# A change to a kernel

A Trainium2 kernel in Tile. Each change is traced through the code before it is run; then its result is given, and at the end why.

## The inputs

From the reference program:

~~~python
D_MODEL = 2048
BATCH = 1
SEQ = 512
DEPTH = 1
CHUNK = 64
PLE_DIM = 256
EPS = 1e-6
ATT_HEAD_DIM = 64
ATT_WIDTH = D_MODEL // 2
ATT_HEADS = ATT_WIDTH // ATT_HEAD_DIM
BAND_CHUNKS = 9
MAX_REL_DIST = 256
GLA_HEADS = 4
GLA_WIDTH = D_MODEL // 2
GLA_DV = GLA_WIDTH // GLA_HEADS
GLA_KEY_WIDTH = GLA_WIDTH // 2
GLA_DK = GLA_KEY_WIDTH // GLA_HEADS
GLA_GATE_RANK = 16
GLA_GATE_TAU = 16.0
MIX_WIDTH = ATT_WIDTH + GLA_WIDTH
IN_SPLITS = (ATT_WIDTH, ATT_WIDTH, ATT_WIDTH,
             GLA_KEY_WIDTH, GLA_KEY_WIDTH,
             GLA_WIDTH, GLA_WIDTH,
             GLA_GATE_RANK)
IN_PROJ_WIDTH = sum(IN_SPLITS)
D_FF = 5632
CONV_WIDTH = 3
kernel_name = "hybrid_chunked_attn_gla_convffn_ple"
_drawn_inputs = setup_inputs
def setup_inputs(seed: int = 0) -> dict:
    key = jax.random.key(seed)
    ks = jax.random.split(key, 20)
    f32 = jnp.float32
    def nrm(k, shape, scale):
        return jax.random.normal(k, shape, f32) * scale
    def gain(k, shape):
        return 1.0 + 0.05 * jax.random.normal(k, shape, f32)
    return {
        "x": nrm(ks[0], (BATCH, SEQ, D_MODEL), 1.0),
        "p": nrm(ks[1], (DEPTH, BATCH, SEQ, PLE_DIM), 1.0),
        "norm_mix_w": gain(ks[2], (DEPTH, D_MODEL)),
        "w_in": nrm(ks[3], (DEPTH, D_MODEL, IN_PROJ_WIDTH), D_MODEL ** -0.5),
        "att_rel_bias": nrm(ks[4], (DEPTH, ATT_HEADS, 2 * MAX_REL_DIST + 1), 0.3),
        "w_gla_gate_up": nrm(ks[5], (DEPTH, GLA_GATE_RANK, GLA_KEY_WIDTH), GLA_GATE_RANK ** -0.5),
        "b_gla_gate": nrm(ks[6], (DEPTH, GLA_KEY_WIDTH), 0.5),
        "gla_norm_w": gain(ks[7], (DEPTH, GLA_DV)),
        "w_out": nrm(ks[8], (DEPTH, MIX_WIDTH, D_MODEL), MIX_WIDTH ** -0.5),
        "norm_ffn_w": gain(ks[9], (DEPTH, D_MODEL)),
        "w_ffn_up": nrm(ks[10], (DEPTH, D_MODEL, 2 * D_FF), D_MODEL ** -0.5),
        "w_ffn_conv": nrm(ks[11], (DEPTH, CONV_WIDTH, 2 * D_FF), CONV_WIDTH ** -0.5),
        "b_ffn_conv": nrm(ks[12], (DEPTH, 2 * D_FF), 0.02),
        "w_ffn_down": nrm(ks[13], (DEPTH, D_FF, D_MODEL), D_FF ** -0.5),
        "norm_ple_w": gain(ks[14], (DEPTH, D_MODEL)),
        "w_ple_gate": nrm(ks[15], (DEPTH, D_MODEL, D_MODEL), D_MODEL ** -0.5),
        "w_ple_proj": nrm(ks[16], (DEPTH, PLE_DIM, D_MODEL), PLE_DIM ** -0.5),
        "final_norm_w": gain(ks[17], (D_MODEL,)),
    }
def setup_inputs(seed=0):
    import zlib
    import numpy as np
    out = dict(_drawn_inputs(seed))
    spreads = {}
    factors = {'gla_norm_w': 2.707, 'b_ffn_conv': 4.21, 'norm_ple_w': 21.289, 'att_rel_bias': 3.219}
    for name, (base, spread) in spreads.items():
        noise = np.random.default_rng([zlib.crc32(name.encode()), seed]).standard_normal(out[name].shape)
        drawn = base * np.exp(spread * noise) if base else spread * noise
        out[name] = __import__('jax').numpy.asarray(drawn.astype(out[name].dtype))
    for name, factor in factors.items():
        out[name] = (out[name] * factor).astype(out[name].dtype)
    return out
~~~

## The kernel

This version passes the check below. Parts that the changes do not touch are left out, as marked.

~~~python
from contextlib import ExitStack
import concourse.bass as bass
import concourse.tile as tile
from concourse import mybir
from concourse.masks import make_identity
from concourse._compat import with_exitstack
F32 = mybir.dt.float32
F32R = mybir.dt.float32r
I32 = mybir.dt.int32
AF = mybir.ActivationFunctionType
ALU = mybir.AluOpType
P = 128
T = 512
# ... lines 14 to 25 left out
PRODUCTS = {"P1": ("L11", "R11", "A"), "P2": ("L12", "R21", "B"), "P6": ("S2", "N2", "A"), "P5": ("S1", "N1", "C"),
            "P7": ("S3", "T3", "A"), "P3": ("S4", "R22", "C"), "P4": ("L22", "T4", "A"),
            "PP": ("L11", None, None)}
PRODUCT_OPERANDS = ("R11", "R21", "N2", "N1", "T3", "R22", "T4")
PLAIN = ("P1", "P2", "P6", "P5", "P7", "P3", "P4")
HALVES = ("P1", "P2", "P6", "P7", "P4", "P5", "P3")
RINGS = {"wr": ("r0", "r1", "r2")}
FRONT_RINGS = {"u": ("u0", "u1"), "c": ("c0",), "x": ("r6",)}
BACK_RINGS = {"u": ("u2", "u3", "u0", "u1"), "c": ("c1", "c2", "c0"), "x": ("x0", "x1")}
PAIR_TAGS = ("r3", "r4", "r5", "r6", "r7", "u0", "u1", "c0")
LATE = ("c1", "x0", "x1", "u2", "u3", "c2", "r8")
@with_exitstack
def encoder_block(ctx: ExitStack, tc: tile.TileContext, A, out):
    nc = tc.nc
    PSUM = bass.MemoryType.PSUM
    cp = ctx.enter_context(tc.tile_pool(name="const", bufs=1))
    tp = ctx.enter_context(tc.tile_pool(name="tmp", bufs=1))
    pg = ctx.enter_context(tc.tile_pool(name="pages", bufs=1))
    dp = ctx.enter_context(tc.tile_pool(name="dram", bufs=1, space=bass.MemoryType.DRAM))
    hp = ctx.enter_context(tc.tile_pool(name="h", bufs=1))
    pctx = ExitStack()
    pm = pctx.enter_context(tc.tile_pool(name="pm", bufs=4, space=PSUM))
    pa = pctx.enter_context(tc.tile_pool(name="pa", bufs=4, space=PSUM))
    class InOrder:
        def __init__(self, engine):
            self.engine, self.on = engine, False
        def __getattr__(self, name):
            f = getattr(self.engine, name)
            def call(*args, **kw):
                ins = f(*args, **kw)
                if self.on:
                    tc.keep_in_program_order(ins)
                return ins
            return call
    vec, act, ten = InOrder(nc.vector), InOrder(nc.scalar), InOrder(nc.tensor)
    syn, pool = InOrder(nc.sync), InOrder(nc.gpsimd)
    def in_order(on, loads=False):
        for e in (vec, act, ten):
            e.on = on
        syn.on = pool.on = loads
    ident = cp.tile([P, P], F32, name="ident")
    make_identity(nc, ident)
    ones = cp.tile([P, P], F32, name="ones")
    nc.gpsimd.memset(ones, 1.0)
    epst = cp.tile([P, 1], F32, name="epst")
# ... lines 71 to 77 stand in the diff
    rtok = cp.tile([P, TT], F32, name="rtok")
    cw = cp.tile([P, 2 * FB, 4], F32, name="cw")
    counts = {}
    rings = dict(RINGS)
    def use_rings(new):
        rings.update(new)
        for ring in new:
            counts[ring] = 0
    def page(ring, name, dt=F32, shape=(P, 1024)):
        tags = rings[ring]
        i = counts.get(ring, 0)
        counts[ring] = i + 1
        tag = tags[i % len(tags)]
        return page_pool(tag).tile(list(shape), dt, tag=tag, name=name)
    late = []
    def page_pool(tag):
        return late[0] if tag in LATE else pg
    aux = [lambda name: pa.tile([P, T], F32, tag="aux", name=name)]
    def psum_mm(name):
        return pm.tile([P, T], F32, tag="mm", name=name)
    def psum_aux(name):
        return aux[0](name)
    chores, hold = [], [1]
    def weight_pages(shift=72):
        i = counts.get("w", 0)
        counts["w"] = i + 1
        o = i % 3 * 1024 + shift
        return w_all[:, o:o + 1024], w_all[:, 3136 + o:4160 + o]
    def wtile(src, name, parts=1, between=None):
        n = src.shape[1]
        raw = page("wr", name + "_r")
        hi, lo = weight_pages()
        w = n // parts
        for i in range(parts):
            if i and between is not None:
                between()
            c = slice(i * w, (i + 1) * w)
            syn.dma_start(raw[:, c], src[:, c])
            if i == 0 and between is not None:
                vec.tensor_copy(hi[:, c], raw[:, c])
            else:
                act.activation(hi[:, c], raw[:, c], AF.Copy)
            vec.tensor_tensor(lo[:, c], raw[:, c], hi[:, c].bitcast(F32), ALU.subtract)
        for _ in range(hold[0]):
# ... lines 122 to 128 left out
    def proj(po, srcs, acts, name, order=None):
# ... lines 130 to 132 left out
        tiles = {}
        for i, kt in enumerate(order):
            h = kt // per
            if h not in tiles:
                tiles[h] = srcs[h] if isinstance(srcs[h], tuple) else wtile(srcs[h], f"{name}_{h}")
            hi, lo = tiles[h]
            o = (kt % per) * P
            mm3(po, hi[:, o:o + P], lo[:, o:o + P], acts[kt], i == 0, i == nk - 1)
    def split(dst, src):
        nc.scalar.activation(dst[:, 0, :], src, AF.Copy)
        nc.vector.tensor_tensor(dst[:, 1, :], src, dst[:, 0, :].bitcast(F32), ALU.subtract)
    def split_scaled(dst, src, col):
        nc.scalar.activation(dst[:, 0, :], src, AF.Copy, scale=col)
        nc.vector.scalar_tensor_tensor(dst[:, 1, :], src, col, dst[:, 0, :].bitcast(F32), ALU.mult, ALU.subtract)
    def sq_acc(src, first, cl=slice(0, T)):
        if first:
            act.activation(acc[:, cl], src, AF.Square)
        else:
            s = tp.tile([P, T], F32, tag="sq", name="sq")[:, cl]
            act.activation(s, src, AF.Square)
            vec.tensor_tensor(acc[:, cl], acc[:, cl], s, ALU.add)
    def rstd_tok(parts, n, dst):
        nt = parts[0].shape[1] // P
        ms = psum_aux("ms")
        for t in range(nt):
            for i, sumsq in enumerate(parts):
                ten.matmul(ms[:, t:t + 1], sumsq[:, t * P:(t + 1) * P], ones[:, 0:1],
                                 start=i == 0, stop=i == len(parts) - 1)
        w = tp.tile([P, 4 * TT], F32, tag="tok", name="tok", bufs=2)
        a, y, t = w[:, 0:nt], w[:, TT:TT + nt], w[:, 2 * TT:2 * TT + nt]
        vec.tensor_scalar(a, ms[:, 0:nt], 1.0 / n, EPS, ALU.mult, ALU.add)
        act.activation(y, a, AF.Sqrt)
        vec.reciprocal(y, y)
        vec.tensor_tensor(t, y, y, ALU.mult)
        vec.scalar_tensor_tensor(t, t, -0.5, a, ALU.mult, ALU.mult)
        vec.scalar_tensor_tensor(dst, t, 1.5, y, ALU.add, ALU.mult)
    def spread_root(pb, rt):
        for t in range(rt.shape[1]):
            ten.matmul(pb[:, t * P:(t + 1) * P], rt[:, t:t + 1].broadcast_to([P, P]), ident, start=True, stop=True)
    def rstd_bc(rt):
        nt = rt.shape[1]
        pb = psum_aux("pb")[:, :nt * P]
        spread_root(pb, rt)
        return pb
    def rstd_wide(ones_r, parts, n, dst, a):
        c = parts[0].shape[1]
        ms = psum_aux("msw")[:, :c]
        for i, q in enumerate(parts):
            ten.matmul(ms, ones_r, q, start=i == 0, stop=i == len(parts) - 1)
        act.activation(dst, ms, AF.Ln, scale=1.0 / n, bias=epst)
        t = tp.tile([P, T], F32, tag="dg", name="nwt")[:, :c]
        vec.tensor_scalar(a, ms, 1.0 / n, EPS, ALU.mult, ALU.add)
        act.activation(dst, dst, AF.Exp, scale=-0.5)
        vec.tensor_tensor(t, dst, dst, ALU.mult)
        vec.scalar_tensor_tensor(t, t, -0.5, a, ALU.mult, ALU.mult)
        vec.scalar_tensor_tensor(dst, t, 1.5, dst, ALU.add, ALU.mult)
    w_all = hp.tile([P, 6 * 1024 + 136], F32R, name="w")
    h_all = hp.tile([P, 8 * 2048], F32R, name="h1")
    def h_view(kt):
        return h_all[:, 1024 * kt:1024 * kt + 1024].rearrange("p (h t) -> p h t", h=2)
    pairs = [pg.tile([P, 2, T], F32, tag=t, name=f"pair_{t}") for t in PAIR_TAGS]
    def xslot(i, name):
        return pairs[i % 8][:, i // 8, :]
    cols = cp.tile([P, 4 * KD + 6], F32, name="cols")
    nmix, nffn, nple, nfin = (cols[:, i * KD:(i + 1) * KD] for i in range(4))
    bgate = cols[:, 4 * KD:4 * KD + 4]
    gnw = cols[:, 4 * KD + 4:4 * KD + 6]
    h1 = []
    first = xslot(0, "x0_0")
    nc.scalar.dma_start(cols, A["cols"])
# ... lines 203 to 213 stand in the diff
        h1.append(h)
        return xt
    def first_values(src, second):
        ps = [psum_mm(f"v0_{t}") for t in range(TT)]
        for kp in range(KD // 2):
            if kp == 4:
                gate_weights()
            xs = []
            if kp > 0:
                xs.append(load_input(2 * kp))
            hi, lo = wtile(src[0, kp], f"wv0_{kp}", 2 if kp < 2 else 1,
                           (lambda: xs.append(load_input(0))) if kp == 0 else None)
            xs.append(load_input(2 * kp + 1))
            sq_acc(xs[0], kp == 0)
            sq_acc(xs[1], False)
            if kp == KD // 2 - 1:
                in_order(True)
                for j in range(4):
                    value_sum_begin("S1", j)
                first_stats()
            values_page(ps, hi, lo, kp)
        next(second)
        values_out(ps, 0, [gt(f"t{t}") for t in range(TT)])
    def values_page(ps, hi, lo, kp):
        for j in range(2):
            kt = 2 * kp + j
# ... lines 240 to 246 stand in the diff
        for t in ts:
            act.activation(tiles[t], ps[t], AF.Copy, scale=rtok[:, t:t + 1])
            pool.dma_start(vgd[2 * c:2 * c + 2, :, t].rearrange("h p v -> p h v"),
                                tiles[t].rearrange("p (h v) -> p h v", h=2))
    def first_stats():
        rstd_tok([acc], D, rtok)
        gate_rank()
        act.activation(rb, rstd_bc(rtok), AF.Copy)
        gate_rank_sum()
    xa = []
    def scratch(name, shape):
        return dp.tile(list(shape), F32, name=name)
    def operand_scratch(name, kb):
        n = (min(4, kb), kb - 4)
        return {(op, g): dp.tile([P, n[g] * 256], F32, name=f"{name}_{op}{g}") for op in OPS for g in range(2)}
    def store_operand(xd, op, k, src):
        c = k % 4 * 256
        nc.sync.dma_start(xd[op, k // 4][:, c:c + 256], src)
    def store_pair(xd, k, a, b, t=None):
        t = (page("x", "tp") if t is None else t).rearrange("p (o t) -> p o t", o=4)
        a0, a1, b0, b1 = a[:, 0:256], a[:, 256:512], b[:, 0:256], b[:, 256:512]
        ops = dict(R11=a0, R21=b0, R22=b1, N1=t[:, 0, :], T3=t[:, 1, :], N2=t[:, 2, :], T4=t[:, 3, :])
        def store(*names):
            for op in names if xd else ():
                store_operand(xd, op, k, ops[op])
        store("R11", "R21", "R22")
        vec.tensor_tensor(ops["N1"], a0, a1, ALU.subtract)
        store("N1")
        vec.tensor_tensor(ops["T3"], b1, a1, ALU.subtract)
        store("T3")
        vec.scalar_tensor_tensor(ops["N2"], ops["N1"], -1.0, b1, ALU.mult, ALU.subtract)
        store("N2")
        vec.scalar_tensor_tensor(ops["T4"], ops["N2"], -1.0, b0, ALU.mult, ALU.subtract)
        store("T4")
        return ops
    H_TAGS = [(op, g) for g in range(2) for op in ("N1", "T3", "T4", "R22")]
    def xtile(op, g, name, dt=F32R):
        if (op, g) not in H_TAGS:
            return xa[0].tile([P, 2, 1024], dt, tag=f"{op}{g}", name=name)
        c = 2048 * H_TAGS.index((op, g))
        return h_all[:, c:c + 2048].rearrange("p (h n) -> p h n", h=2)
    mixd = operand_scratch("mix", 8)
# ... lines 289 to 291 left out
    def aux_bank(name):
        nbank[0] += 1
        return pp_.tile([P, T], F32, tag=aux_tags[nbank[0] % len(aux_tags)], name=name)
    class Stage:
        def __init__(self, name, units, kb, xd, weights, after, sums, edge, last=PLAIN, begin=None, begin_at=0,
# ... lines 297 to 302 left out
            n = len(units)
            how = [ends[0] or edge] * 2 + [sums] * (n - 4) + [ends[1] or edge] * 2
            self.units = [Unit(self, u, last if i >= n - 2 else PLAIN, how[i])
                          for i, u in enumerate(units)]
            for i in range(n):
                self.units[i].pos = i
            if single:
                self.groups = [[u] for u in self.units]
                return
            self.units[0].first = True
            for i in range(2):
                self.units[i].head = i
                self.units[n - 2 + i].last = i
            self.groups = [self.units[:2]] + [[u] for u in self.units[2:-2]] + [self.units[-2:]]
# ... lines 317 to 320 left out
        def load(self, op, g):
            w = self.n[g] * 256
            t = xtile(op, g, f"{self.name}_{op}{g}")
            self.x[op, g] = t
            load = nc.sync.dma_start(t[:, 1, :w].bitcast(F32), self.xd[op, g][:, :w])
            if self is wo and op == "N2":
# ... lines 327 to 330 left out
        def split_page(self, op, g):
            t = self.x[op, g] = xtile(op, g, f"{self.name}_{op}{g}")
            act.activation(t[:, 0], self.page, AF.Copy)
            vec.tensor_tensor(t[:, 1], self.page, t[:, 0].bitcast(F32), ALU.subtract)
        def split(self, op, g, body=True, tails=(0, 1)):
# ... lines 336 to 338 left out
            if body:
                act.activation(t[:, 0, :w], raw.bitcast(F32), AF.Copy)
                vec.tensor_tensor(raw, raw.bitcast(F32), t[:, 0, :w].bitcast(F32), ALU.subtract)
            if self.chained and g == 1:
                for i in tails:
                    c, src = slice(512 + 256 * i, 768 + 256 * i), self.tail[i][op]
                    act.activation(t[:, 0, c], src, AF.Copy)
# ... lines 346 to 349 left out
    class Unit:
        def __init__(self, stage, u, order, sums):
# ... lines 352 to 365 left out
            self.left = dict(A=4, B=1, C=2)
# ... lines 367 to 400 left out
    def sum_begin(unit, name):
        q = {"S1": "L21", "S3": "L21", "S2": "L11", "S4": "L12"}[name]
        sumd[unit, name] = scratch(f"{unit.stage.name}{unit.u}_{name}", (P, 1152))[:, :unit.stage.kb * P]
# ... lines 404 to 408 left out
    def sum_chores(units):
        todo = [(u, name) for u in units for name in ("S1", "S3", "S2", "S4")]
# ... lines 411 to 450 left out
    def prep_high(i, own=None):
# ... lines 452 to 459 left out
        if i + 1 < len(steps):
            nxt, p = steps[i + 1]
            q = PRODUCTS[p][0]
            if (nxt is unit or nxt.paired) and (q != "S4" or "P6" in nxt.w) and (unit, q) != (front.units[6], "S2"):
# ... lines 464 to 466 left out
        key = name
        if unit.sums != "memory":
            key = {"S4": "S2"}.get(name, "L21" if name == "S3" and unit.sums != "dma" else name)
        raw = unit.w[key]
        hi, lo = own or weight_pages(places.get(i, 24))
        act.activation(hi[:, :n], raw[:, :n], AF.Copy)
        unit.w[prod] = hi, lo
        return unit, key, hi[:, :n], lo[:, :n], raw[:, :n]
    def prep_low(p):
        if p:
            unit, key, hi, lo, raw = p
            vec.tensor_tensor(lo, raw, hi.bitcast(F32), ALU.subtract)
            used(unit, key)
    banks = [f"b{i}" for i in range(3)]
    def bank(name):
        tag = banks.pop(0)
        return tag, pp_.tile([P, T], F32, tag=tag, name=name)
    def product(unit, prod, at=None, between=None):
        if prod == "PP":
            return embedding(unit)
        _, op, b = PRODUCTS[prod]
# ... lines 488 to 492 left out
        st = unit.stage
        kb = st.kb
        for p in range(3):
            for k in range(kb):
                if p * kb + k == at:
                    between()
                x = st.piece(op, k)[:, p % 2]
# ... lines 500 to 502 left out
    def collect(unit, prod):
# ... lines 504 to 517 left out
        if quarter not in unit.have:
            unit.have.add(quarter)
            act.activation(dst, t, AF.Copy, scale=float(sign))
# ... lines 521 to 525 left out
    x_in = A["x"].rearrange("(s m) p t -> m p s t", s=2)
    streams = [x_in] + [scratch(f"x{i}d", (8, P, 2, T)) for i in (1, 3)]
    h2d, h3d = operand_scratch("h2", 8), operand_scratch("h3", 8)
    gd = [operand_scratch(f"g{i}", n // 2) for i, n in enumerate(CHUNKS)]
    x3d = scratch("x3d", (8, P, 2, T))
    def load_x(src, unit):
        unit.xs = page("c", "xs").rearrange("p (s t) -> p s t", s=2)
        load = nc.sync.dma_start(unit.xs, src[unit.u])
        if unit.stage is wo and unit.pos < 3:
# ... lines 535 to 538 left out
    def squares(unit, at, c=slice(0, T)):
        def square(s):
            if unit.first and s == 0:
                act.activation(acc[:, c], unit.xs[:, s, c], AF.Square)
            else:
                sqt[unit, s] = tp.tile([P, T], F32, tag=("sq", "dg")[s], name="sq")[:, c]
# ... lines 545 to 549 left out
        return [(at + i, j, lambda f=f, s=s: f(s)) for i, j, f, s in ((0, 2, square, 0), (1, 2, square, 1), (1, k, add, 0), (2, k, add, 1))]
    sqt = {}
    def weighted(col, unit):
        m = unit.u
        for s in range(2):
            act.activation(unit.o[:, s, :], unit.xs[:, s, :], AF.Copy, scale=col[:, m + 8 * s:m + 8 * s + 1])
    def last_quarter(nxt, col):
        def quarter(unit, name):
# ... lines 558 to 560 left out
            if name == "C11":
                t = page("x", "tp").rearrange("p (o t) -> p o t", o=4)
# ... lines 563 to 566 left out
            def scale():
                act.activation(unit.o[:, s, c], unit.xs[:, s, c], AF.Copy, scale=col[:, m + 8 * s:m + 8 * s + 1])
# ... lines 569 to 578 left out
    def after_norm(dst, xd, col):
        def after(unit):
            if unit.last is not None:
                return [(1, 0, lambda: nc.sync.dma_start(dst[unit.u], unit.xs))] + squares(unit, 6 + unit.last * 2)
            return [(0, 1, lambda: residual(dst, unit)), (1, 2, lambda: weighted(col, unit)),
                    (2, 1, lambda: store_pair(xd, unit.u, unit.o[:, 0, :], unit.o[:, 1, :]))] + squares(unit, 3 + (unit.head == 1))
# ... lines 585 to 590 left out
    held = {}
    def after_up(unit):
# ... lines 593 to 607 left out
        def join():
            ci, k, second = unit.slot
            if second:
                store_pair(gd[ci], k, held[0], unit.c[:, 1, :])
# ... lines 612 to 620 left out
    def weigh_block(u, xs, s):
        act.activation(xs[:, s, :], xs[:, s, :], AF.Copy, scale=nfin[:, u + 8 * s:u + 8 * s + 1])
# ... lines 623 to 631 left out
    stages = [Stage("wo", list(range(8)), 8, mixd, blk2(A["w_out"]), after_norm(streams[1], h2d, nffn), "s3", "dma", ends=("memory", None),
                    begin=lambda u: load_x(streams[0], u), begin_at=10, chained=True)]
    order, f0, slots = [], 0, {}
    for ci, n in enumerate(CHUNKS):
# ... lines 636 to 641 left out
    stages.append(Stage("up", order, 8, h2d, lambda f, q: A["w_up"][f + FB * (q[1] == "2"), int(q[2]) - 1], after_up,
                        "dma", "dma", ends=("memory", None), chained=True, pace=(22, 5.8), late={-FB: -1, -3: 2, -2: 6, -1: 12}))
    stages[0].quarter = last_quarter(lambda: stages[3], nffn)
    for u in stages[1].units:
        u.slot = slots[u.u]
# ... lines 647 to 653 left out
    def embedding(unit):
        hi, lo = unit.w["PP"]
        done = {}
        def multiply(i):
            pp = done[i] = psum_aux("pp")
# ... lines 659 to 661 left out
        def move(i):
            if i % 2 == 0:
                o = pg.tile([P, 1024], F32, tag="u1", name="pp_o") if (unit.u, i) == (1, 2) else page("c", "pp_o")
                done["o"] = o.rearrange("p (s t) -> p s t", s=2)
            act.activation(done["o"][:, i % 2, :], done[i], AF.Copy)
            if i % 2:
                m = 4 * unit.u + i - 1
                nc.gpsimd.dma_start(ppd[m % 8:m % 8 + 2, m // 8].rearrange("m p t -> p m t"), done["o"])
# ... lines 670 to 678 left out
        wo.split_page("N2", 0)
        move(2)
        move(3)
    def load_bias(h):
        for s in range(2):
            for r, n in ((slice(0, 64), T - CHUNK), (slice(64, P), T)):
                nc.sync.dma_start(bias[0][r, s, :n], A["bias"][h + s, r, :n])
    TILES = ((3,), (2,), (1, 0))
    att, bias = [], []
    ypair = []
    def attend(unit):
        b, M = unit.u, {}
        o = unit.o
        def tile_(name, cols, dt=F32, tag=None, bufs=1):
            return att[0].tile([P, cols], dt, tag=tag or name, name=name, bufs=bufs)
        def load_e():
            load_bias(2 * b)
        def load_v():
            M["V"] = tile_("va", T).rearrange("p (k v) -> p k v", k=TT)
            nc.sync.dma_start(M["V"], vad[b])
        def high():
            for n in ("Q", "Kh", "Kl"):
                for s in range(2):
                    M[n, s] = tile_(f"{n}{s}", T + 64, F32R)[:, 16:16 + T] if n == "Q" else tile_(f"{n}{s}", T, F32R)
            for s in range(2):
                a = slice(s * 64, s * 64 + 64)
                act.activation(M["Q", s][a], o[a, 0, :], AF.Copy, scale=0.125)
                for r in (a, slice(64 - s * 64, 128 - s * 64)):
                    act.activation(M["Kh", s][r], o[a, 1, :], AF.Copy)
        def low():
            for s in range(2):
                a, z = slice(s * 64, s * 64 + 64), slice(64 - s * 64, 128 - s * 64)
                vec.scalar_tensor_tensor(M["Q", s][z], o[a, 0, :], 0.125, M["Q", s][a].bitcast(F32), ALU.mult, ALU.subtract)
                vec.tensor_tensor(M["Kl", s][a], o[a, 1, :], M["Kh", s][a].bitcast(F32), ALU.subtract)
        def low_copy():
            for s in range(2):
                a, z = slice(s * 64, s * 64 + 64), slice(64 - s * 64, 128 - s * 64)
                act.activation(M["Kl", s][z], M["Kl", s][a].bitcast(F32), AF.Copy)
        def scores(h):
            for s in range(2):
                psc = M["psc", s, h] = psum_aux("psc")
                for i, qt in enumerate(TILES[h]):
                    w = slice(256 * i, 256 * i + max(P * (qt + 1), 256))
                    nn = w.stop - w.start
                    ql = M["Q", s][:, qt * P:(qt + 1) * P]
                    ten.matmul(psc[:, w], ql, M["Kh", s][:, :nn], start=True, stop=False)
                    ten.matmul(psc[:, w], ql, M["Kl", s][:, :nn], start=False, stop=True)
        def soft(h):
            t, at = (tile_("scb", 768) if h == 1 else tile_("sc", 1024)), 0
            for s in range(2):
                for i, qt in enumerate(TILES[h]):
                    n = P * (qt + 1)
                    sc = M["sc", s, qt] = t[:, at:at + n]
                    mx = M["mx", s, qt] = tile_("mx", 4, bufs=8)
                    at += n
                    vec.tensor_tensor_reduce(sc, M["psc", s, h][:, 256 * i:256 * i + n], bias[0][:, s, T - n:T], 1.0, -3.0e38,
                                             ALU.add, ALU.max, mx[:, 0:1])
                    vec.tensor_scalar(mx[:, 1:2], mx[:, 0:1], -1.0, None, ALU.mult)
                    act.activation(sc, sc, AF.Exp, bias=mx[:, 1:2], accum_out=mx[:, 2:3])
        def normal(h):
            for s in range(2):
                for qt in TILES[h]:
                    sc, mx = M["sc", s, qt], M["mx", s, qt]
                    vec.reciprocal(mx[:, 3:4], mx[:, 2:3])
                    vec.tensor_scalar(sc, sc, mx[:, 3:4], None, ALU.mult)
        def turn(h):
            for s in range(2):
                ptr = M["ptr", s] = psum_aux("ptr")
                for i, qt in enumerate(TILES[h]):
                    for kt in range(qt + 1):
                        ten.transpose(ptr[:, (2 * i + kt) * P:(2 * i + kt + 1) * P], M["sc", s, qt][:, kt * P:(kt + 1) * P], ident)
        def evict(h):
            n = 3 * P if h else T
            if h < 2:
                M["PTt"] = tile_("PT", 3 * T)
# ... lines 754 to 763 stand in the diff
                        ten.matmul(M["y"][s * 64:(s + 1) * 64, qt * P:(qt + 1) * P], M["V"][:, kt, s * 64:(s + 1) * 64],
                                   M["PT", h][:, s, o:o + P], start=kt == 0, stop=kt == qt)
        def result():
# ... lines 767 to 778 stand in the diff
        g = unit.u - 8
        unit.on = page("x" if g == 0 else "c", "on").rearrange("p (s t) -> p s t", s=2)
        nc.sync.dma_start(unit.on, ond[g])
    def after_gates(unit):
        g = unit.u - 8
        def times():
            vec.tensor_tensor(unit.o, unit.o, unit.on, ALU.mult)
        def pair():
            ops = store_pair(mixd if g < 2 else None, 4 + g, unit.o[:, 0, :], unit.o[:, 1, :])
            if g >= 2:
                tails[g - 2] = ops
        load = [] if g == 2 else [(0, 0, lambda: load_on(unit))]
        return load + [(0, 1, lambda: act.activation(unit.o, unit.o, AF.Silu)), (2 * (g in (1, 2)), 2, times), (2 * (g in (1, 2)), 3, pair)]
    def front_weights(u, q):
        j = ({"1": u, "2": 8 + u}[q[1]] if u < 8 else 24 + 2 * (u - 8) + (q[1] == "2") if u < 12 else
             {"1": 20, "2": 16}[q[1]] + u - 12)
        return A["w_blk"][j, int(q[2]) - 1]
    front = Stage("in", [12, 13, 14, 15] + list(range(12)), 8, None, front_weights,
                  lambda u: (attend if u.u < 8 else after_gates if u.u < 12 else linear)(u), "dma",
                  "dma", single=True, late={-4: 6, -12: 3, -11: 2, -10: 1})
    embed = Stage("pp", [0, 1, 2, 3], 8, None, lambda u, q: A["w_ple_proj"][u], lambda u: [], "dma", "dma", single=True)
    for u in embed.units:
        u.order, u.uses, u.made = ("PP",), dict(L11=1), set()
    for ci, n in enumerate(CHUNKS):
        stages.append(Stage(f"dn{ci}", list(range(8)), n // 2, gd[ci], blk2(A[f"w_dn{ci}"]),
                            after_add if ci < 2 else after_norm(streams[2], h3d, nple),
                            "dve", "dma", begin=(lambda u: load_x(streams[1], u)) if ci == 2 else None, begin_at=0, late={},
                            ends=("memory" if ci != 1 else None, "memory" if ci == 2 else None)))
    stages.append(Stage("pg", list(range(8)), 8, h3d, blk2(A["w_ple_gate"]), after_gate, "dma", "dma", last=HALVES, ends=("memory", None),
                        begin=load_gate, begin_at=9, chained=True, pace=(15, 5.3), late={-8: 1}))
    summed = [u for st in (stages[0], stages[1], stages[2], stages[5], stages[4]) for u in st.units if u.sums == "memory"]
    assert [u.stage.name for u in summed[::2]] == ["wo", "up", "dn0", "pg", "dn2", "dn2"]
    stages[4].quarter = last_quarter(lambda: stages[7], nple)
    stages[0].tail = tails
    stages[:0] = [front, embed]
    wo = stages[2]
    units = [u for st in stages for u in st.units]
    steps = []
    base = {}
    for st in stages:
        for group in st.groups:
            base[group[0]] = base[group[-1]] = len(steps)
            steps += [(u, p) for p in group[0].order for u in group]
            for u in group:
                u.paired = len(group) > 1
            need = [[(u, name) for name in (NEEDS[u.sums] if u.stage is not embed else ("L11",))] for u in group]
            wanted += [e for es in zip(*need) for e in es]
    places = {}
    def place(i):
        places[i + (1 - i) % 3] = 0
    for unit, at in ((front.units[13], 1), (front.units[14], -2)):
        place(base[unit] + at)
    plain = [i for i, (_, p) in enumerate(steps) if p == "PP"]
    for i in plain:
# ... lines 833 to 842 stand in the diff
        i0 = base[a.units[-1]]
        for n, p in enumerate(PLAIN):
            op = PRODUCTS[p][1]
            for g in range(2):
                start = 2 * n + 2 + g
                if g and b.chained:
                    start = max(start, 5)
                at = 2 * n + (11 if g else 8)
                k = 3
                if g and b.chained and op in ("R21", "T4"):
                    at, k = max(at, 15), 0 if op == "R21" else 3
                if b.chained and op == "N1":
                    at = 17 + g
                agenda[i0 + start].append((0, lambda b=b, op=op, g=g: b.load(op, g)))
                agenda[i0 + at].append((k, lambda b=b, op=op, g=g: b.split(op, g)))
    i0 = base[front.units[-1]]
    for op, loads, splits, tail in (("R11", (1, 1), ((7, 9), (8, 9)), (8, 1)), ("R21", (6, 6), ((9, 3), (9, 3)), (10, 1)),
                                    ("N2", (None, 7), (None, (10, 3)), (12, 1)), ("N1", (7, 8), ((12, 3), (13, 3)), (14, 1)),
                                    ("T3", (9, 10), ((14, 3), (15, 3)), (16, 3)), ("R22", (11, 12), ((16, 3), (17, 3)), (18, 3)),
                                    ("T4", (13, 14), ((18, 3), (19, 3)), (20, 3))):
        for g in range(2):
            if (op, g) == ("N2", 0):
                agenda[i0 + 7].append((0, lambda: wo.load_page("N2", 0, pg.tile([P, 1024], F32, tag="u0", name="wo_n2"))))
                continue
            agenda[i0 + loads[g]].append((0, lambda op=op, g=g: wo.load(op, g)))
            agenda[i0 + splits[g][0]].append((splits[g][1], lambda op=op, g=g: wo.split(op, g, True, (0,) if g else ())))
        agenda[i0 + tail[0]].append((tail[1], lambda op=op: wo.split(op, 1, False, (1,))))
    def embedding_load(raw):
        nc.sync.dma_start(raw.rearrange("p (k t) -> p k t", k=2), A["p"].rearrange("k p t -> p k t"))
        return raw
    def embedding_split(raw):
        t = xtile("N2", 0, "ps")
        ps_[:] = [t[:, 0], t[:, 1]]
        act.activation(ps_[0], raw, AF.Copy)
        vec.tensor_tensor(ps_[1], raw, ps_[0].bitcast(F32), ALU.subtract)
    raws = {}
    agenda[i0 + 2].append((0, lambda: raws.update(p=embedding_load(pg.tile([P, 1024], F32, tag="u0", name="pT")))))
    agenda[i0 + 6].append((1, lambda: embedding_split(raws["p"])))
    def attention_done():
        actx.close()
        late.append(ctx.enter_context(tc.tile_pool(name="late", bufs=1, side="right", reuse_waits="tile")))
        use_rings(BACK_RINGS)
        banks.append("b3")
        free.extend(("r6", "r7", "r8"))
        issue()
        nc.sync.dma_start(cw, A["conv"])
# ... lines 889 to 891 left out
    for i, f in enumerate(sum_chores(summed[:4])):
        agenda[11 + 5 * i].append((0, f))
    for i, f in enumerate(sum_chores(summed[4:])):
        agenda[base[stages[3].units[2]] + 10 * i].append((0, f))
    agenda[base[front.units[11]] + 7 + 12].append((5, attention_done))
    agenda[base[wo.units[0]]].append((0, more_banks))
    for st in stages:
        for group in st.groups:
            for n, u in enumerate(group):
                if st.begin:
                    wait = st.begin_at + 9 * n * (st.name == "dn0") if u.head is not None else 2 * n * (u.last is not None)
                    if st.pace and len(group) == 1:
                        wait = int(st.pace[0] + st.pace[1] * u.pos) - 5 - base[u] + base[st.units[0]]
                    if st.name == "dn0" and u.pos == 2:
                        wait = 5
                    agenda[base[u] + n + wait].append((0, lambda u=u: u.stage.begin(u)))
# ... lines 908 to 944 left out
    for n in range(2):
        u = stages[-1].units[n - 2]
        at = end + 4 + n
        agenda[at].append((1, lambda u=u: vec.tensor_tensor(u.o[:, 0, lo_half], u.o[:, 0, lo_half], rb[:, lo_half], ALU.mult)))
        agenda[at + 1].append((2, lambda u=u: act.activation(u.o[:, 0, lo_half], u.o[:, 0, lo_half], AF.Sigmoid)))
        agenda[at + 2].append((1, lambda u=u: gated(u, 0, lo_half)))
# ... lines 951 to 956 left out
    def rstd_begin(ms):
        n = ms.shape[1]
        w = tp.tile([P, 4 * TT], F32, tag="tok", name="tok", bufs=2)
# ... lines 960 to 972 left out
    def norm_step(i, by_dma):
# ... lines 974 to 979 left out
        elif i == 13 and by_dma:
            norm["all"] = tp.tile([P, T], F32, tag="dg", name="roots")
# ... lines 982 to 985 left out
        elif i == 15 and not by_dma:
            act.activation(rb, norm["pb"], AF.Copy)
        elif i == 17 and by_dma:
            act.activation(rb.rearrange("q (t p) -> q t p", t=TT), norm["all"].rearrange("q (p t) -> q t p", t=TT), AF.Copy)
# ... lines 990 to 994 left out
    VALUE_BANKS = {"P1": "A", "P2": "B", "P4": "D", "P5": "C", "P6": "A", "P3": "C", "P7": "A"}
    SUM_TAGS = ("r4", "r5", "r7", "u0")
    def value_page(name, j):
        return A["w_v_a"][int(name[1]) - 1, 4 * (int(name[2]) - 1) + j]
# ... lines 999 to 1015 left out
    def value_split(v, n):
        if n < len(v["pages"]):
            raw = v["raw"].pop(n)
            hi, lo = v["tiles"][n] = weight_pages(72 if n < 26 else 24)
            act.activation(hi, raw, AF.Copy)
# ... lines 1021 to 1032 left out
            hi, lo = v["tiles"].pop(n)
# ... lines 1034 to 1044 left out
    def values_collect(v, prod):
# ... lines 1046 to 1048 left out
        for quarter, sign, done in parts:
            c, h = int(quarter[1]) - 1, int(quarter[2]) - 1
            for i in range(2):
                dst = xslot(VALUE_SLOTS[quarter] + 8 * i, "va")
                if quarter not in v["have"]:
                    act.activation(dst, acc2[i], AF.Copy, scale=float(sign))
                else:
                    vec.tensor_tensor(dst, dst, acc2[i], ALU.add if sign > 0 else ALU.subtract)
                if done:
# ... lines 1058 to 1066 left out
    xa.append(ctx.enter_context(tc.tile_pool(name="xa", bufs=1, side="right")))
# ... lines 1068 to 1073 left out
    nc.gpsimd.affine_select(causal, causal, pattern=[[1, P]], compare_op=ALU.is_ge, fill=0, base=0, channel_multiplier=-1)
# ... lines 1075 to 1077 left out
    def gate_weights():
        nc.scalar.activation(ones_r, ones, AF.Copy)
        upr, gl = gt("t9"), gt("t10", 256)
        nc.gpsimd.memset(upr[96:P], 0.0)
        for i in range(3):
            nc.sync.dma_start(upr[32 * i:32 * i + 32], A["gate_up"])
        nc.sync.dma_start(gl, A["w_gate"])
        up2 = G["up2"] = gt("t8", T, F32R)
        nc.scalar.activation(up2, upr, AF.Copy)
# ... lines 1087 to 1091 left out
    def halves(key, make, c, src, names, k):
        if key not in held_tiles:
            held_tiles[key] = make()
        t, w = held_tiles[key], src.shape[1]
        act.activation(t[:, 0, c:c + w], src, AF.Copy)
        vec.tensor_tensor(t[:, 1, c:c + w], src, t[:, 0, c:c + w].bitcast(F32), ALU.subtract)
        for i, name in enumerate(names):
# ... lines 1099 to 1117 left out
    def gate_rank():
        plr = psum_aux("plr")
        for kt in range(KD):
            g = 32 * (kt % 4)
            ten.matmul(plr[g:g + 16], G["gl"][:, kt * 16:kt * 16 + 16], xslot(kt, ""), start=kt < 4, stop=kt >= KD - 4)
        G["plr"] = plr
    def gate_rank_sum():
        plr, lf = G["plr"], gt("S", 768)[0:16, :T]
        G["lf"] = lf
        act.activation(lf, plr[0:16], AF.Copy)
        for g in range(32, P, 32):
            vec.tensor_tensor(lf, lf, plr[g:g + 16], ALU.add)
    def gate_low():
# ... lines 1131 to 1133 left out
        act.activation(lr, rb, AF.Copy, scale=0.0)
        act.activation(lr[0:16], lf, AF.Copy)
        act.activation(lr[64:80], lf, AF.Copy)
# ... lines 1137 to 1179 left out
    def second_values(src):
        raw, tiles = {}, {}
# ... lines 1182 to 1190 left out
        def split_page(k):
            if k < KD // 2:
                hi, lo = tiles[k] = weight_pages()
                act.activation(hi, raw[k], AF.Copy)
# ... lines 1195 to 1228 left out
    def linear(unit):
# ... lines 1230 to 1232 left out
        M = {}
# ... lines 1234 to 1237 left out
        def load_v():
# ... lines 1239 to 1249 left out
        def turn():
# ... lines 1251 to 1262 left out
        def turned():
            act.activation(G["kT"], M["pkt"], AF.Copy)
        def from_start():
            vec.tensor_tensor(pairs_(eb)[:, :, 1], pairs_(eb)[:, :, 1], half(0, 0), ALU.mult)
        def updates():
            two = [psum_aux("pu") for _ in range(2)]
# ... lines 1269 to 1277 left out
        def outputs():
            M["po"] = [psum_aux("po") for _ in range(2)]
# ... lines 1280 to 1285 left out
        def out_squares():
# ... lines 1287 to 1292 left out
            M["sq"] = tp.tile([P, T], F32, tag="sq", name="osq")
            act.activation(M["s2"], M["po"][0], AF.Square)
            act.activation(M["sq"], M["po"][1], AF.Square)
            for v in range(2):
                act.activation(M["o"][v], M["po"][v], AF.Copy)
        def square_sum():
            vec.tensor_tensor(M["s2"], M["s2"], M["sq"], ALU.add)
        def square_high():
            act.activation(G["s"][:, 0], M["s2"], AF.Copy)
# ... lines 1302 to 1311 left out
        def root():
            rg = M["rg"] = tp.tile([P, T], F32, tag="sq", name="rg")
            act.activation(rg, M["ms"], AF.Ln, scale=1.0 / 256, bias=epst)
            act.activation(rg, rg, AF.Exp, scale=-0.5)
        def root_end():
            t, rg = tp.tile([P, T], F32, tag="dg", name="nwt"), M["rg"]
# ... lines 1318 to 1320 left out
        def normal(v):
# ... lines 1322 to 1326 left out
        return [(0, 0, load_v), *ahead, (2, 4, turn), (3, 1, mask), (3, 2, turned), (4, 1, from_start),
                (4, 4, updates), (5, 1, states), (5, 4, outputs), (6, 2, out_squares), (7, 1, square_sum), (7, 2, square_high),
                (8, 1, square_low), (8, 4, mean), (9, 1, root), (10, 1, root_low), (10, 1, root_end),
                (11, 1, lambda: [normal(v) for v in range(2)]), (11, 2, store)]
    def linear_pages():
        t = pg.tile([P, 2, T], F32, tag="r7", name="attn_kT")
# ... lines 1333 to 1335 left out
    va = dict(pages=[(p, j) for p in VALUE_ORDER for j in range(4)], raw={}, sum={}, tiles={}, have=set())
# ... lines 1337 to 1342 left out
    def second_out(ts):
        if not out_tiles:
            out_tiles.extend((gt("t8"), gt("t9"), gt("S", 768)[:, :T], tp.tile([P, T], F32, tag="sq", name="v_out")))
        values_out(va["first"], 1, out_tiles, ts)
    for n, *fs in ((0, (second_out, (0, 1)), (spread_differences, 4)),
# ... lines 1348 to 1353 left out
                   *((i, (value_load, va, 24 + j)) for j, i in enumerate((7, 8, 11, 12))),
# ... lines 1355 to 1360 left out
    second = second_values(A["w_v_g"])
    first_values(A["w_v_g"], second)
    for _ in second:
# ... lines 1364 to 1373 left out
    pp_ = ctx.enter_context(tc.tile_pool(name="banks", bufs=1, space=PSUM, reuse_waits="tile"))
    for t in range(4):
        pp_.tile([P, T], F32, tag=f"b{t}", name="unused")
# ... lines 1377 to 1380 left out
        att.append(actx.enter_context(tc.tile_pool(name="att", bufs=1, side="right", reuse_waits="tile")))
    def first_bias():
        bias.append(pg.tile([P, 2, T], F32, tag="r7", name="bias"))
        vec.memset(bias[0][0:64, :, T - CHUNK:T], NEG)
        load_bias(0)
    agenda[base[front.units[4]] + 9].append((0, first_bias))
    agenda[base[front.units[4]] + 12].append((0, open_attention))
    agenda[base[front.units[14]] + 5].append((0, lambda: load_on(front.units[14])))
    use_rings(FRONT_RINGS)
    for i, (unit, prod) in enumerate(steps[:-4]):
        st = unit.stage
        now[0] = i
        todo = sorted(agenda[i], key=lambda x: x[0])
# ... lines 1394 to 1396 left out
        behind = i == base[front.units[6]]
# ... lines 1398 to 1409 left out
        if st.chained and st is not wo:
            norm_step(i - base[st.units[0]], st is not stages[-1])
# ... lines 1412 to 1419 left out
        if st.chained and st is not wo and unit.head is not None and i == base[unit] + 11:
            norm_root()
        if st is stages[-1] and unit.last is not None:
            if prod == "P4" and unit is units[-2]:
                times_norm(unit, 1, lo_half)
        elif prod == unit.order[-1]:
            begin = i + 1
            if st.pace:
                begin = max(begin, base[st.units[0]] + int(st.pace[0] + st.pace[1] * unit.pos))
            if unit.pos - len(st.units) in st.late:
                begin += st.late[unit.pos - len(st.units)]
            for at, k, f in st.after(unit):
                agenda[begin + at].append((k, f))
    sums = []
    def sums_by_token(parts, ms=None, done=True):
# ... lines 1435 to 1438 left out
        for n, q in enumerate(parts):
            for t in range(2):
                ten.matmul(ms[:, t:t + 1], q[:, t * P:t * P + P], ones[:, 0:1], start=first and n == t == 0,
                           stop=done and n == len(parts) - 1, skip_group_check=True)
        return ms
    def root_begin(ms):
        w = tp.tile([P, 4 * TT], F32, tag="tok", name="tok", bufs=2)
# ... lines 1446 to 1458 left out
    def finish(c, r, ms, queue=None):
        for m in ms:
            n = len(finished)
            if n % 2 == 0:
                done_page[:] = [spare("done") if len(free) > 4 else page("u", "done")]
# ... lines 1464 to 1468 left out
    u6, u7 = units[-2:]
    x3[6], x3[7] = u6.xs, u7.xs
    def weigh_part(unit, ss, c):
        for s in ss:
            m = unit.u + 8 * s
            act.activation(unit.xs[:, s, c], unit.xs[:, s, c], AF.Copy, scale=nfin[:, m:m + 1])
    def turn(n):
# ... lines 1476 to 1481 left out
    def turned_out(n, t, r):
# ... lines 1483 to 1485 left out
        act.activation(o, t, AF.Copy, scale=r[:, n // 2:n // 2 + 1])
# ... lines 1487 to 1494 left out
    def turned_first_out(m, t, r):
        o = spare("turned")[:, :T]
        for i in range(2):
            c = slice(256 * i, 256 * i + 256)
            act.activation(o[:, c], t[:, c], AF.Copy, scale=r[:, i:i + 1])
        nc.sync.dma_start(out[0, m], o.rearrange("p (s t) -> p s t", s=2))
    lo, hi = lo_half, hi_half
    sq = lambda u, s, c: sq_page[u][:, s, c]
# ... lines 1503 to 1544 left out
    vec.tensor_tensor(sq(u7, 0, hi), u7.xs[:, 0, hi], u7.xs[:, 0, hi], ALU.mult)
    m1 = sums_by_token([acc[:, hi], sq(u6, 1, hi), sq(u7, 1, hi), sq(u6, 0, hi)], done=False)
    m1 = sums_by_token([sq(u7, 0, hi)], m1)
    turned = [turn(n) for n in range(3)]
# ... lines 1549 to 1553 left out
    turned.append(turn(3))
# ... lines 1555 to 1572 left out
def _layout(x, p, norm_mix_w, w_in, att_rel_bias, w_gla_gate_up, b_gla_gate, gla_norm_w,
# ... lines 1574 to 1596 left out
    for ci, n in enumerate(CHUNKS):
# ... lines 1598 to 1603 left out
def kernel(**inputs):
# ... lines 1605 to 1607 left out
    arrays = _layout(**{k: np.asarray(v) for k, v in inputs.items()})
    nc = bacc.Bacc("TRN2", target_bir_lowering=False, num_devices=1, dynamic_dma_scratch_size=4096)
    A = {}
    for n, a in arrays.items():
        A[n] = nc.dram_tensor("in_" + n, a.shape, mybir.dt.from_np(a.dtype), kind="ExternalInput").ap()
    out = nc.dram_tensor("out_0", (2, KD // 2, P, 2, 256), F32, kind="ExternalOutput").ap()
    with tile.TileContext(nc) as tc:
        encoder_block(tc, A, out)
    r = run_bass_kernel_spmd(nc, [{"in_" + n: a for n, a in arrays.items()}], core_ids=[0])
# ... lines 1617 to 1624 left out
    for n in range(4):
        for j in range(2):
            m, t = 2 * (n % 2) + j, n // 2
            place = h[2 * (n % 2) + t + 8 * j].reshape(P, 2, P)
            for b in range(2):
                y[m + 8 * b, :, 256 + t * P:384 + t * P] = place[:, b].T
    return np.ascontiguousarray(y.reshape(D, T).T).reshape(1, T, D)
~~~

## The check

Each version is built for the chip and then run in the instruction-level simulator with its race detector on. The run must end, and the outputs must be finite and agree with the reference within bounds. A version can fail by a data race, a semaphore race, a deadlock, NaN or inf, wrong values, a read of memory that it has not written, or a refusal by the build. The simulator fills memory that was never written with NaN and refuses most reads of bytes that still belong to an earlier tile. Tile gives a tile its slot at its first write; tiles of one tag take their slots in the order in which the code first writes them, while other ready work may be reordered; a deadlock over slots is found when the kernel is built. The race detector takes semaphore waits and drains, with what follows from them, as order. Queue order serves between TensorE's matmuls and transposes, except in the row-tile case below; on another engine it does not order a compute instruction's write after an earlier compute instruction's read, whatever the distance. It also counts as data races, when nothing orders them, two engines on one PSUM bank and 32-partition quadrant, reads included; two matmuls from different row tiles of one tiling mode into one bank and quadrant; and two Pool instructions in which different Q7 cores both read or both write the same 16 partitions, the cores being counted from each operand's start partition. A wait on an engine's compute instruction covers its earlier compute instructions. Most reads of SBUF or PSUM bytes last written under another tensor's name are refused, padding included.

## Change 1, to the kernel above

~~~diff
--- before.py
+++ after.py
@@ -71,7 +71,7 @@
     nc.gpsimd.memset(epst, EPS)
     warm = cp.tile([P, 1], F32, name="warm")
     pw = pa.tile([P, T], F32, tag="aux", name="pw")
-    for _ in range(8):
+    for _ in range(9):
         nc.tensor.matmul(pw[:, :P], ones, ones, start=True, stop=True)
     acc = cp.tile([P, T], F32, name="acc")
     rb = cp.tile([P, T], F32, name="rb")
@@ -203,11 +203,7 @@
     nc.scalar.activation(warm, ones[:, 0:1], AF.Copy)
     def load_input(kt):
         xt = xslot(kt, f"x0_{kt}") if kt else first
-        if kt == 0:
-            nc.scalar.dma_start(xt[:, :P], A["x"][kt, :, :P])
-            nc.sync.dma_start(xt[:, P:], A["x"][kt, :, P:])
-        else:
-            nc.sync.dma_start(xt, A["x"][kt])
+        nc.sync.dma_start(xt, A["x"][kt])
         h = h_view(kt)
         for c in (slice(0, P), slice(P, T)) if kt == 0 else (slice(0, T),):
             split_scaled(h[:, :, c], xt[:, c], nmix[:, kt:kt + 1])
@@ -240,7 +236,7 @@
             wh = hi[:, j * T:(j + 1) * T]
             wl = lo[:, j * T:(j + 1) * T]
             every = [(t, n) for t in range(TT) for n in range(3)]
-            for t, n in sorted(every, key=lambda e: (e[0] > 0, e[1])) if kt == 0 else every:
+            for t, n in sorted(every, key=lambda e: e[1]) if kt == 0 else every:
                 sl = slice(t * P, (t + 1) * P)
                 ten.matmul(ps[t], h1[kt][:, n // 2, sl], (wh, wl, wh)[n], start=kt == n == 0, stop=kt == KD - 1 and n == 2)
     def values_out(ps, c, tiles, ts=range(TT)):
@@ -754,10 +750,9 @@
             pt = M["PT", h] = M["PTt"][:, 768 * (h == 2):][:, :2 * n].rearrange("p (s t) -> p s t", s=2)
             for s in range(2):
                 act.activation(pt[:, s], M["ptr", s][:, :n], AF.Copy)
-        def values(h):
-            if h == 0:
-                M["y"] = pp_.tile([P, T], F32, tag="b3", name="py")
-            for i, qt in enumerate(TILES[h]):
+        def values():
+            M["y"] = pp_.tile([P, T], F32, tag="b3", name="py")
+            for h, i, qt in ((h, i, qt) for h in range(3) for i, qt in enumerate(TILES[h])):
                 for kt in range(qt + 1):
                     for s in range(2):
                         o = (2 * i + kt) * P
@@ -767,12 +762,14 @@
             if b % 2 == 0:
                 ypair[:] = [page("c", "yp").rearrange("p (s t) -> p s t", s=2)]
             act.activation(ypair[0][:, b % 2, :], M["y"], AF.Copy)
-        items = [(2, 7, load_e if b else lambda: None), (2, 2, high), (3, 1, low), (4, 2, low_copy), (5, 0, load_v), (11, 1, result)]
+        done = 13 if b < 3 else 14 if b < 7 else 11
+        items = [(2, 7, load_e if b else lambda: None), (2, 2, high), (3, 1, low), (4, 2, low_copy), (9 - b // 7, 0, load_v),
+                 (done, 4, values), (done + 1, 1, result)]
         if b % 2:
-            items.append((12, 1, lambda: store_pair(mixd, b // 2, ypair[0][:, 0, :], ypair[0][:, 1, :])))
+            items.append((done + 2, 1, lambda: store_pair(mixd, b // 2, ypair[0][:, 0, :], ypair[0][:, 1, :])))
         for h in range(3):
             items += [(t + h, k, lambda f=f, h=h: f(h)) for t, k, f in (
-                (5, 6, scores), (6, 1, soft), (7, 1, normal), (7, 5, turn), (8, 1, evict), (8 + (h == 1), 4, values))]
+                (5, 6, scores), (6, 1, soft), (7, 1, normal), (7, 5, turn), (8, 1, evict))]
         return items
     tails = [None, None]
     def load_on(unit):
@@ -833,10 +830,8 @@
         if i % 3 < 2:
             places[i] = (72, 8)[i % 3]
     for st in stages[2:]:
-        for at in (3, *range(16, 7 * len(st.units) - 14, 21)):
+        for at in (0 if st.name == "wo" else 3, *range(13 if st.name == "up" else 16, 7 * len(st.units) - 14, 21)):
             place(base[st.units[0]] + at)
-        if st.name in ("wo", "up"):
-            place(base[st.units[0]] + {"wo": 0, "up": 12}[st.name])
     agenda = [[] for _ in range(len(steps) + 60)]
     now = [0]
     for a, b in zip(stages[2:], stages[3:]):
~~~

### Trace

1. The hunks in the order of the diff.
- Warm-up: `range(8)` becomes `range(9)`. It touches PSUM tile `pw`, tag "aux", and reads `ones`.
- `load_input`: page 0 arrives by one DMA on `nc.sync` in place of a scalar and a sync DMA. It touches `xslot(0)`, that is `pairs[0][:, 0, :]`.
- `values_page`: for `kt == 0` the twelve matmuls are sorted by `n` alone. It touches the four "mm" banks.
- `values`: three calls `values(h)` become one call over all `h`. It touches `M["y"]` in tag "b3", the views `M["PT", h]` in tag "PT", and `M["V"]`.
- `items`: `load_v` moves from 5 to 9 (8 for b = 7). `values` moves to `done` = 13, 14 or 11, `result` to `done + 1`, and `store_pair` to `done + 2`.
- `place`: one place per stage moves; "wo" loses 3 and "up" loses 12 and 16, 37 and so on for 13, 34 and so on. It touches the shifts of `w_all`.

2. Warm-up. One more matmul `nc.tensor.matmul(pw[:, :P], ones, ones, start=True, stop=True)` goes to the same columns of the same bank on the same engine. Its neighbours are identical full-array matmuls, and the Trainium skill states that matmuls complete in program order. `start=True` clears the bank's bits and overwrites. This closes.

3. `load_input(0)`. Does the single DMA write everything that is read? `nc.sync.dma_start(xt, A["x"][kt])` covers all 512 columns under the same name, and `split_scaled` reads columns 0:128 and then 128:512. Both wait for the one DMA through Tile's own semaphores. The scale `nmix` comes from `cols`, whose DMA is unchanged. This closes.

4. `values_page`. With `sorted(every, key=lambda e: e[1])` the stable order is (0,0),(1,0),(2,0),(3,0),(0,1) and so on to (3,2). The question is whether one group's start clears another's partial sum. Each `ps[t]` is [P, 512] F32 = 2 KiB, its own bank out of `bufs=4`. `start=kt == n == 0` is true for the first matmul in each bank only. `stop` stands at the last kt, which keeps the unsorted order. This closes.

5. `place`. `places[i + (1 - i) % 3] = 0` always lands on an index that is 1 modulo 3. For offset 13 or 16, which differ by 3, the landing index only moves by 3 from the same base; offsets 0 and 3 likewise. A shift of 0 on a slot-0 page covers columns 0:1024, against 24:1048 by default, so its neighbour from 1048 is not reached. The landing class is the same as before for every changed index, so if one page is taken per step the slot is the same too. Some preparation lines are left out, so this closes only as far as the printed lines show.

6. `M["V"]`. Tag "va" has one buffer. `load_v` of unit b + 1 stands at 9 after that unit's beginning, about 7 steps after unit b's, so it is at about 16 relative to b. `values` of unit b is at 13 or 14. The write follows the last read in program order; for b = 7 the load at 8 is about 15 relative to b = 6, whose `values` is at 14. The `late` entries 3, 2, 1 for the first attention units bring successive beginnings to 6 apart, giving 15 against 13. This closes.

7. "b3" and the ending of the attention. For b = 7, `done` = 11 gives `result` at (12, 1), before `attention_done` at `base[front.units[11]] + 7 + 12` with key 5. So `actx.close()` and `banks.append("b3")` come after the last read of `M["y"]`. `store_pair` at 13 reads only `ypair` and a ring page. This closes.

8. The "PT" tiles. `evict` is unchanged: `if h < 2: M["PTt"] = tile_("PT", 3 * T)`, and `tile_` has `bufs=1`. One unit therefore makes two tiles of tag "PT": tile X for h = 0 (columns 0:1024 used), and tile Y for h = 1 (0:768) and h = 2 (768:1536). Who still reads X when Y is first written?

9. Old order for one unit: `evict(0)` at (8, 1), `values(0)` at (8, 4), `evict(1)` at (9, 1), `evict(2)` at (10, 1), `values(1)` and `values(2)` at (10, 4). X's last reader is `values(0)`, ahead of Y's first write, so the slot is free in time.

10. New order for b = 0: `evict(0)` at (8, 1), `evict(1)` at (9, 1), `evict(2)` at (10, 1), and only then `values` at (13, 4). Its loop `for h in range(3)` reads `M["PT", 0]`, which lies in X. So X is released only after the h = 0 matmuls of step 13, while `act.activation(pt[:, s], M["ptr", s][:, :n], AF.Copy)` of `evict(1)` needs X's slot at step 9.

11. Could the scheduler pull the h = 0 matmuls forward and resolve it? They depend only on X, on `V` and on "b3". But `ten` and `act` are `InOrder`, and `in_order(True)` is set at the end of `first_values`, so `tc.keep_in_program_order(ins)` holds both engines to code order. No line printed after it turns this off.

12. Follow the cycle. ACT stands at `evict(1)` of step 9. Every later ACT instruction waits behind it: `evict(2)`, and the `act.activation(hi[:, :n], raw[:, :n], AF.Copy)` in `prep_high` for the products of steps 12 and 13. TensorE, in order, has those products before the `values` matmuls, and a product needs its `hi` from ACT. So TensorE stops before `values`, X is not released, and ACT does not move.

13. Does the preparation run far enough ahead to escape? All of the products from step 9 to step 13 would need their `hi` before `evict(1)` of step 9. `weight_pages` rotates three pages (`i % 3`), and the page of step 12 is the page of step 9, whose matmuls end only in step 9. In program order its `hi` is written after `evict(1)` is queued or later. The cycle therefore stands. The later units with `values` at 13 or 14 have the same shape.

14. Ranking. Hunks 1 to 3 and the moved loads close, and the placement change closes on the printed lines. The single-slot "PT" tag, now holding X until a read that sits behind Y's first write, is a slot cycle between ACT and TensorE at the first attention unit. It is met when the kernel is built, before any value is computed. The only escape would be program order being switched off in an unseen line. The forecast is a deadlock.

Verdict before the run: it deadlocks (chance of passing: 5 in 100).

### Result

The version deadlocked.

~~~text
DeadlockException: Deadlock detected!
Tile s1_6072 (needed by I-6073, InstDMACopy from kernel.py::55) is waiting for a slot of tag 'r7' of pool 'pages' (bufs=1); all of that tag's slots are held by bias_2969.
Tile va_3752 (needed by I-3753, InstDMACopy from kernel.py::694) is waiting for a slot of tag 'va' (without tag= or offset=, a tile's tag is its name) of pool 'att' (bufs=1); all of that tag's slots are held by va_3416.
Tile l12_3549 (needed by I-3550, InstDMACopy from kernel.py::55) is waiting for a slot of tag 'r5' of pool 'pages' (bufs=1); all of that tag's slots are held by s1_3227.
Tile s1_3587 (needed by I-3588, InstDMACopy from kernel.py::55) is waiting for a slot of tag 'r1' of pool 'pages' (bufs=1); all of that tag's slots are held by l12_3192.
Tile s3_3699 (needed by I-3700, InstDMACopy from kernel.py::55) is waiting for a slot of tag 'r2' of pool 'pages' (bufs=1); all of that tag's slots are held by s3_3287.
Tile PT_3419 (needed by I-3420, InstActivation from kernel.py::55) is waiting for a slot of tag 'PT' (without tag= or offset=, a tile's tag is its name) of pool 'att' (bufs=1); all of that tag's slots are held by PT_3340.
Tile l22_3771 (needed by I-3772, InstDMACopy from kernel.py::55) is waiting for a slot of tag 'r0' of pool 'pages' (bufs=1); all of that tag's slots are held by s2_3468.
Tile l11_3839 (needed by I-3840, InstDMACopy from kernel.py::55) is waiting for a slot of tag 'r4' of pool 'pages' (bufs=1); all of that tag's slots are held by l11_3470.
Tile psc_3530 (needed by I-3531, InstMatmult from kernel.py::55) is waiting for a slot of tag 'b5' of pool 'banks' (bufs=1); all of that tag's slots are held by ptr_3403.
If the tiles on a line above must be live at the same time, raise bufs= for their tag or give some of them another tag.
  line 1609, in kernel: with tile.TileContext(nc) as tc:
~~~

## Trying a fix

Steps 8 to 12 found this fault: PT_3419, wanted by I-3420, is the tile that evict(1) writes, and PT_3340 is the one that evict(0) filled. Only the h = 0 matmuls have to precede evict(1); va_3752, psc_3530 and the weight pages likely queue behind it. A second PT buffer would cost 6 KiB per partition, with unseen room.

~~~diff
--- before.py
+++ after.py
@@ -751,7 +751,8 @@
             for s in range(2):
                 act.activation(pt[:, s], M["ptr", s][:, :n], AF.Copy)
-        def values():
-            M["y"] = pp_.tile([P, T], F32, tag="b3", name="py")
-            for h, i, qt in ((h, i, qt) for h in range(3) for i, qt in enumerate(TILES[h])):
+        def values(hs):
+            if 0 in hs:
+                M["y"] = pp_.tile([P, T], F32, tag="b3", name="py")
+            for h, i, qt in ((h, i, qt) for h in hs for i, qt in enumerate(TILES[h])):
                 for kt in range(qt + 1):
                     for s in range(2):
@@ -764,6 +765,6 @@
             act.activation(ypair[0][:, b % 2, :], M["y"], AF.Copy)
         done = 13 if b < 3 else 14 if b < 7 else 11
-        items = [(2, 7, load_e if b else lambda: None), (2, 2, high), (3, 1, low), (4, 2, low_copy), (9 - b // 7, 0, load_v),
-                 (done, 4, values), (done + 1, 1, result)]
+        items = [(2, 7, load_e if b else lambda: None), (2, 2, high), (3, 1, low), (4, 2, low_copy), (8, 0, load_v),
+                 (9, 0, lambda: values((0,))), (done, 4, lambda: values((1, 2))), (done + 1, 1, result)]
         if b % 2:
             items.append((done + 2, 1, lambda: store_pair(mixd, b // 2, ypair[0][:, 0, :], ypair[0][:, 1, :])))
~~~

The h = 0 matmuls at (9, 0) release the first PT tile before evict(1) at (9, 1). The load of V at 8 falls 14 or 15 steps into the previous unit, after its values at 13 or 14, and the new "b3" tile at 15 or 16 follows the result at 14 or 15. No space is added. The remaining risk is a fault in the moved late work or in left-out lines that this deadlock hid. Chance of passing: 83 in 100.

The patched version passed the check.

The run confirms that releasing the first PT tile before `evict(1)` ends the deadlock. The rest of the change passed together with it, and the patched version was not run on a chip. The patch cures the fault. It gives up the single late `values` pass for h = 0, and the load of V at 9, which moves to 8. A tag of its own for the h = 0 tile would serve too, if space allows.

## Why change 1 failed

The check gives the order: tiles of one tag are first written in code order. `tile_("PT", 3 * T)` has `bufs=1`, so the second tile of a unit gets the slot only after the last read of the first. Before the change `values(0)` at (8, 4) was that read and stood ahead of `evict(1)` at (9, 1), which protected the same `evict` lines.

On a chip. The build stops while the instructions are being ordered, so no program exists and nothing reaches a chip.

The trace in hindsight. Steps 9 and 10 decided the case and hold. Step 1's "one place per stage moves" is wrong as worded: only "wo" and "up" change, "wo" by losing a place and "up" by a whole series.

Step 12 closed the cycle through the `hi` copies in `prep_high`. The message shows what is likely a shorter link, scores waiting for a bank that `ptr` holds, which the trace did not list. Step 13's page argument and step 5's placement rested on left-out preparation lines. The pass of the patched version agrees with step 5's result. Step 6's conclusion, that "va" is no separate fault, also agrees with it, though the load was tested there at 8 and not at 9.

To carry over. When reads of a tag's tiles are moved later, list the tag's first writes in code order. For each one that needs a slot still held, check that the last read which frees the slot does not wait, through data, slots or kept program order, for that write or for anything held behind it.
